# Attention logits: 64-row half-array matmuls on packed keys, with logit banks and head order rearranged

A Trainium2 kernel in raw Bass, reviewed for correctness before it was run.

## The reference

~~~python
import math
import jax
import jax.numpy as jnp
from jax import lax
import numpy as np
D_MODEL = 1024
BATCH = 1
SEQ = 256
DEPTH = 2
N_A_LAYERS = DEPTH // 2
N_B_LAYERS = DEPTH - N_A_LAYERS
N_DENSE_LAYERS = (DEPTH + 1) // 2
N_MOE_LAYERS = DEPTH // 2
HGRN_EXPAND = 128
HGRN_HEADS = D_MODEL // HGRN_EXPAND
HGRN_DK = HGRN_EXPAND
HGRN_DV = D_MODEL // HGRN_HEADS
HGRN_CHUNK = 64
SWA_HEAD_DIM = 64
SWA_Q_HEADS = D_MODEL // SWA_HEAD_DIM
SWA_KV_HEADS = 4
SWA_GROUP = SWA_Q_HEADS // SWA_KV_HEADS
WINDOW = 128
REL_BUCKETS = 32
REL_MAX_DIST = 128
D_FF_DENSE = 2816
N_EXPERTS = 8
TOP_K = 2
D_FF_EXPERT = 3584
MOE_BLOCK = 256
NORM_EPS = 1e-6
kernel_name = 'hybrid_hgrn2_swa_yoco_moe'
def rmsnorm(x, gain):
    xf = x.astype(jnp.float32)
    y = xf * lax.rsqrt(jnp.mean(xf * xf, axis=-1, keepdims=True) + NORM_EPS)
    return (y * gain.astype(jnp.float32)).astype(x.dtype)
def hgrn2_mixer(hn, w_in, lb, g_norm, w_out):
    B, S, _ = hn.shape
    nc = S // HGRN_CHUNK
    proj = hn @ w_in
    q, f_raw, i_in, o_gate = jnp.split(proj, 4, axis=-1)
    lbf = lb.astype(jnp.float32)
    f = lbf + (1.0 - lbf) * jax.nn.sigmoid(f_raw.astype(jnp.float32))
    log_f = jnp.log(f)
    k = 1.0 - f
    def to_chunks(t, d):
        return t.astype(jnp.float32).reshape(B, nc, HGRN_CHUNK, HGRN_HEADS, d).transpose(1, 0, 3, 2, 4)
    qc = to_chunks(q, HGRN_DK)
    kc = to_chunks(k, HGRN_DK)
    vc = to_chunks(i_in, HGRN_DV)
    gc = to_chunks(log_f, HGRN_DK)
    causal = jnp.tril(jnp.ones((HGRN_CHUNK, HGRN_CHUNK), dtype=bool))
    def chunk_step(state, inp):
        qt, kt, vt, gt = inp
        b = jnp.cumsum(gt, axis=2)
        rel = b[:, :, :, None, :] - b[:, :, None, :, :]
        decay = jnp.exp(jnp.where(causal[:, :, None], rel, -jnp.inf))
        scores = jnp.einsum('bhtd,bhsd,bhtsd->bhts', qt, kt, decay)
        o = scores @ vt + jnp.einsum('bhtd,bhde->bhte', qt * jnp.exp(b), state)
        b_last = b[:, :, -1:, :]
        new_state = jnp.exp(b_last[:, :, 0, :])[..., None] * state + jnp.einsum(
            'bhsd,bhse->bhde', kt * jnp.exp(b_last - b), vt)
        return new_state, o
    s0 = jnp.zeros((B, HGRN_HEADS, HGRN_DK, HGRN_DV), jnp.float32)
    _, o = lax.scan(chunk_step, s0, (qc, kc, vc, gc))
    o = o.transpose(1, 0, 3, 2, 4).reshape(B, S, HGRN_HEADS, HGRN_DV)
    o = rmsnorm(o, g_norm).reshape(B, S, HGRN_HEADS * HGRN_DV)
    o = o * jax.nn.silu(o_gate.astype(jnp.float32))
    return o.astype(hn.dtype) @ w_out
def shared_kv(h, kv_norm, kv_w, k_gain):
    B, S, _ = h.shape
    nb = S // WINDOW
    hn = rmsnorm(h, kv_norm)
    kv = hn @ kv_w
    k, v = jnp.split(kv, 2, axis=-1)
    k = rmsnorm(k.reshape(B, S, SWA_KV_HEADS, SWA_HEAD_DIM), k_gain)
    v = v.reshape(B, S, SWA_KV_HEADS, SWA_HEAD_DIM)
    def band(t):
        tp = jnp.pad(t.astype(jnp.float32), ((0, 0), (WINDOW, 0), (0, 0), (0, 0)))
        tb = tp.reshape(B, nb + 1, WINDOW, SWA_KV_HEADS, SWA_HEAD_DIM)
        return jnp.concatenate([tb[:, :-1], tb[:, 1:]], axis=2)
    return band(k), band(v)
def rel_bucket(n):
    max_exact = REL_BUCKETS // 2
    nf = jnp.maximum(n, 1).astype(jnp.float32)
    large = max_exact + (jnp.log(nf / max_exact) / math.log(REL_MAX_DIST / max_exact)
                         * (REL_BUCKETS - max_exact)).astype(jnp.int32)
    large = jnp.minimum(large, REL_BUCKETS - 1)
    return jnp.where(n < max_exact, n, large)
def swa_attention(hn, k_band, v_band, w_q, q_gain, sink, rel_bias, w_o):
    B, S, _ = hn.shape
    nb = S // WINDOW
    q = (hn @ w_q).reshape(B, S, SWA_Q_HEADS, SWA_HEAD_DIM)
    q = rmsnorm(q, q_gain)
    qb = q.astype(jnp.float32).reshape(B, nb, WINDOW, SWA_KV_HEADS, SWA_GROUP, SWA_HEAD_DIM)
    scores = jnp.einsum('bnqkgd,bnskd->bnkgqs', qb, k_band) * (SWA_HEAD_DIM ** -0.5)
    qi = jnp.arange(WINDOW)[:, None]
    kj = jnp.arange(2 * WINDOW)[None, :]
    dist = qi + WINDOW - kj
    in_win = (dist >= 0) & (dist < WINDOW)
    bias = rel_bias.astype(jnp.float32)[rel_bucket(jnp.maximum(dist, 0))]
    bias = bias.transpose(2, 0, 1).reshape(SWA_KV_HEADS, SWA_GROUP, WINDOW, 2 * WINDOW)
    first_ok = (jnp.arange(nb)[:, None] > 0) | (jnp.arange(2 * WINDOW)[None, :] >= WINDOW)
    valid = in_win[None, :, :] & first_ok[:, None, :]
    logits = jnp.where(valid[None, :, None, None], scores + bias, -jnp.inf)
    sink_l = sink.astype(jnp.float32).reshape(SWA_KV_HEADS, SWA_GROUP)[None, None, :, :, None, None]
    m = jnp.maximum(jnp.max(logits, axis=-1, keepdims=True), sink_l)
    p = jnp.exp(logits - m)
    probs = p / (jnp.sum(p, axis=-1, keepdims=True) + jnp.exp(sink_l - m))
    out = jnp.einsum('bnkgqs,bnskd->bnqkgd', probs, v_band).reshape(B, S, SWA_Q_HEADS * SWA_HEAD_DIM)
    return out.astype(hn.dtype) @ w_o
def swiglu(hn, w_gate, w_up, w_down):
    return (jax.nn.silu(hn @ w_gate) * (hn @ w_up)) @ w_down
def moe_swiglu(hn, w_router, w_gate, w_up, w_down):
    B, S, D = hn.shape
    T = B * S
    A = T * TOP_K
    xt = hn.reshape(T, D)
    logits = (xt @ w_router).astype(jnp.float32)
    top_logit, top_idx = lax.top_k(logits, TOP_K)
    gates = jax.nn.softmax(top_logit, axis=-1)
    flat_e = top_idx.reshape(A)
    flat_tok = jnp.repeat(jnp.arange(T, dtype=jnp.int32), TOP_K)
    flat_g = gates.reshape(A)
    order = jnp.argsort(flat_e, stable=True)
    s_e = flat_e[order]
    s_tok = flat_tok[order]
    s_g = flat_g[order]
    counts = jnp.bincount(flat_e, length=N_EXPERTS)
    padded = (counts + MOE_BLOCK - 1) // MOE_BLOCK * MOE_BLOCK
    pad_end = jnp.cumsum(padded)
    pad_start = pad_end - padded
    grp_start = jnp.cumsum(counts) - counts
    dest = pad_start[s_e] + jnp.arange(A) - grp_start[s_e]
    m_pad = A + N_EXPERTS * MOE_BLOCK
    n_blk = m_pad // MOE_BLOCK
    row_tok = jnp.zeros((m_pad,), jnp.int32).at[dest].set(s_tok)
    row_g = jnp.zeros((m_pad,), jnp.float32).at[dest].set(s_g)
    blk_e = jnp.minimum(jnp.searchsorted(pad_end, jnp.arange(n_blk) * MOE_BLOCK, side='right'),
                        N_EXPERTS - 1)
    xs = xt[row_tok].reshape(n_blk, MOE_BLOCK, D)
    def expert_block(args):
        xb, e = args
        hid = jax.nn.silu(xb @ w_gate[e]) * (xb @ w_up[e])
        return hid @ w_down[e]
    yb = lax.map(expert_block, (xs, blk_e)).reshape(m_pad, D)
    y = jnp.zeros((T, D), hn.dtype).at[row_tok].add(
        (yb.astype(jnp.float32) * row_g[:, None]).astype(hn.dtype))
    return y.reshape(B, S, D)
def setup_inputs(seed: int = 0) -> dict:
    key = jax.random.key(seed)
    ks = jax.random.split(key, 24)
    D = D_MODEL
    f32 = jnp.float32
    def w(k, shape, fan_in):
        return jax.random.normal(k, shape, f32) * (fan_in ** -0.5)
    def gain(k, shape):
        return 1.0 + 0.05 * jax.random.normal(k, shape, f32)
    q_width = SWA_Q_HEADS * SWA_HEAD_DIM
    kv_width = 2 * SWA_KV_HEADS * SWA_HEAD_DIM
    return {
        'x': jax.random.normal(ks[0], (BATCH, SEQ, D), f32),
        'hgrn_w_in': w(ks[1], (N_A_LAYERS, D, 4 * D), D),
        'hgrn_lb': 0.1 * jax.random.normal(ks[2], (DEPTH + 1, D), f32),
        'hgrn_gnorm': gain(ks[3], (N_A_LAYERS, HGRN_DV)),
        'hgrn_w_out': w(ks[4], (N_A_LAYERS, D, D), D),
        'swa_w_q': w(ks[5], (N_B_LAYERS, D, q_width), D),
        'swa_q_gain': gain(ks[6], (N_B_LAYERS, SWA_HEAD_DIM)),
        'swa_sink': jax.random.normal(ks[7], (N_B_LAYERS, SWA_Q_HEADS), f32),
        'swa_w_o': w(ks[8], (N_B_LAYERS, q_width, D), q_width),
        'kv_norm': gain(ks[9], (D,)),
        'kv_w': w(ks[10], (D, kv_width), D),
        'k_gain': gain(ks[11], (SWA_HEAD_DIM,)),
        'rel_bias': 0.5 * jax.random.normal(ks[12], (REL_BUCKETS, SWA_Q_HEADS), f32),
        'attn_norm': gain(ks[13], (DEPTH, D)),
        'ffn_norm': gain(ks[14], (DEPTH, D)),
        'ffn_w_gate': w(ks[15], (N_DENSE_LAYERS, D, D_FF_DENSE), D),
        'ffn_w_up': w(ks[16], (N_DENSE_LAYERS, D, D_FF_DENSE), D),
        'ffn_w_down': w(ks[17], (N_DENSE_LAYERS, D_FF_DENSE, D), D_FF_DENSE),
        'moe_router': w(ks[18], (N_MOE_LAYERS, D, N_EXPERTS), D),
        'moe_w_gate': w(ks[19], (N_MOE_LAYERS, N_EXPERTS, D, D_FF_EXPERT), D),
        'moe_w_up': w(ks[20], (N_MOE_LAYERS, N_EXPERTS, D, D_FF_EXPERT), D),
        'moe_w_down': w(ks[21], (N_MOE_LAYERS, N_EXPERTS, D_FF_EXPERT, D), D_FF_EXPERT),
    }
def reference(x, hgrn_w_in, hgrn_lb, hgrn_gnorm, hgrn_w_out, swa_w_q, swa_q_gain, swa_sink,
              swa_w_o, kv_norm, kv_w, k_gain, rel_bias, attn_norm, ffn_norm, ffn_w_gate,
              ffn_w_up, ffn_w_down, moe_router, moe_w_gate, moe_w_up, moe_w_down):
    h = x
    lb_all = jnp.cumsum(jax.nn.softmax(hgrn_lb.astype(jnp.float32), axis=0), axis=0)
    k_band = None
    v_band = None
    for l in range(DEPTH):
        hn = rmsnorm(h, attn_norm[l])
        if l < N_A_LAYERS:
            a = l
            h = h + hgrn2_mixer(hn, hgrn_w_in[a], lb_all[l], hgrn_gnorm[a], hgrn_w_out[a])
        else:
            bi = l - N_A_LAYERS
            h = h + swa_attention(hn, k_band, v_band, swa_w_q[bi], swa_q_gain[bi], swa_sink[bi],
                                  rel_bias, swa_w_o[bi])
        hn = rmsnorm(h, ffn_norm[l])
        if l % 2 == 0:
            h = h + swiglu(hn, ffn_w_gate[l // 2], ffn_w_up[l // 2], ffn_w_down[l // 2])
        else:
            h = h + moe_swiglu(hn, moe_router[l // 2], moe_w_gate[l // 2], moe_w_up[l // 2],
                               moe_w_down[l // 2])
        if l == N_A_LAYERS - 1:
            k_band, v_band = shared_kv(h, kv_norm, kv_w, k_gain)
    return h
_drawn_inputs = setup_inputs
def setup_inputs(seed=0):
    import zlib
    import numpy as np
    out = dict(_drawn_inputs(seed))
    spreads = {}
    factors = {}
    for name, (base, spread) in spreads.items():
        noise = np.random.default_rng([zlib.crc32(name.encode()), seed]).standard_normal(out[name].shape)
        drawn = base * np.exp(spread * noise) if base else spread * noise
        out[name] = jnp.asarray(drawn.astype(out[name].dtype))
    for name, factor in factors.items():
        out[name] = (out[name] * factor).astype(out[name].dtype)
    return out
~~~

## The kernel before

This version passed the check below.

Parts that the change does not touch are left out, as marked.

~~~python
import math
from contextlib import ExitStack
import numpy as np
import concourse.bass as bass
from concourse import mybir
P = 128
D = 1024
KT = D // P
T = 256
TT = T // P
HEADS, HD = 8, 128
CH = 64
NCH = T // CH
QH, KVH, AD = 16, 4, 64
GRP = QH // KVH
WIN = 128
BUCKETS, MAX_DIST = 32, 128
FF = 2816
E, FE = 8, 3584
FKT = FE // P
EPS = 1e-6
MASKED = -1e30
CW = 2048
RAW, SPLIT = 6, 3
LEAD = 2
N_IN, N_OUT, N_FF, N_DOWN, N_K, N_Q, N_V, N_O = 16, 4, 2 * FF // 256, FF // 256, 1, 4, 1, 4
C_OUT = N_IN
C_FF = C_OUT + N_OUT
C_DOWN = C_FF + N_FF
C_KV = C_DOWN + N_DOWN
C_Q = C_KV + N_K
C_V = C_Q + N_Q
C_O = C_V + N_V
C_MOE = C_O + N_O
CAP, GRPS, GTOK = 96, 3, 32
SUPERS = ((0, 512), (2048, 384))
N_UP, N_DN = 4 * KT, FE // 256
UP_RING, DN_RING = RAW + 2, 7
MAX_ITEMS = 13
ROWS = 1408
ZERO_ROW = ROWS - 1
K_ID, K_ANTI, K_TRI, K_STRICT, K_IOTA, K_HOT, K_MASK, K_END = 0, 128, 256, 640, 768, 896, 1280, 1664
K_ZERO, K_ALL = K_END, K_END + D
# ... lines 44 to 66 left out
def build_program(nc, a, out):
    f32, f32r = mybir.dt.float32, mybir.dt.float32r
    i32, u32 = mybir.dt.int32, mybir.dt.uint32
    ALU, ACT, AX = mybir.AluOpType, mybir.ActivationFunctionType, mybir.AxisListType
    MUL, ADD, SUB = ALU.mult, ALU.add, ALU.subtract
# ... lines 72 to 97 left out
    scratch = nc.dram_tensor("bias_rows", [QH, 3 * P], f32, kind="Internal").ap()
    slot_rows = nc.dram_tensor("slot_rows", [ROWS, D], f32, kind="Internal").ap()
    x_rows = slot_rows.rearrange("r (q d) -> (r q) d", q=4)
    ctx = ExitStack()
    with ctx:
        def sb(stack, name, shape, dt=f32):
            return stack.enter_context(nc.sbuf_tensor(name, shape, dt))
        def sem(name):
            return ctx.enter_context(nc.semaphore(name))
# ... lines 107 to 149 left out
        og = sb(s, "og", [P, TT, D])
        sc = sb(s, "sc", [P, 2, 3 * P])
        mid = sb(s, "mid", [P, HEADS, NCH])
        tot = sb(s, "tot", [P, HEADS, NCH])
        dec = sb(s, "dec", [P, 6, HEADS])
        s.close()
        s = ExitStack()
        mid_hi = sb(s, "mid_hi", [P, FF // P, T], f32r)
        mid_lo = sb(s, "mid_lo", [P, FF // P, T], f32r)
        ff_silu = sb(s, "ff_silu", [P, 2, 512])
        ff_hid = sb(s, "ff_hid", [P, 2, 512])
        s.close()
        s = ExitStack()
        bias_rev = sb(s, "bias_rev", [P, QH, 2 * P])
        vt = sb(s, "vt", [P, TT, 256])
        kT = sb(s, "kT", [P, 2, KVH, T])
        aqT = sb(s, "aqT", [P, QH // 2, T])
        prs = [sb(s, "pr0", [P, 12, P])]
        pTs = [sb(s, "pT0", [P, 12, P])]
        kvs = ExitStack()
        kv_hi = sb(kvs, "kv_hi", [P, KT, T], f32r)
        kv_lo = sb(kvs, "kv_lo", [P, KT, T], f32r)
        kvs.close()
        pairs = ExitStack()
        prs.append(sb(pairs, "pr1", [P, 12, P]))
        pTs.append(sb(pairs, "pT1", [P, 12, P]))
        pairs.close()
        over_kv = sb(s, "over_kv", [P, 2 * KT * T])
        kk = pTs[0][:, 0:4, :].rearrange("p (t k) c -> p t (k c)", t=TT)
        ksq = prs[0][:, 0:4, :].rearrange("p (t k) c -> p t (k c)", t=TT)
        k2 = prs[0][:, 4:12, :].rearrange("p (t g) (i e) -> p t g i e", t=TT, i=2)
        mx = sb(s, "mx", [P, KVH, TT, GRP])
        negm = sb(s, "negm", [P, KVH, TT, GRP])
        sinkd = sb(s, "sinkd", [P, KVH, TT, GRP])
        rsum = sb(s, "rsum", [P, KVH, TT, GRP])
        s.close()
        dense.close()
# ... lines 187 to 227 left out
        banks = [ctx.enter_context(nc.psum_tensor(f"bank{i}", [P, 512], f32)) for i in range(8)]
# ... lines 229 to 271 left out
        lb_exp = sem("lb_exp")
        ln_ready = sem("ln_ready")
        rel_ready = sem("rel_ready")
        exp_ready = sem("exp_ready")
        q_scaled = sem("q_scaled")
        expk_ready = sem("expk_ready")
        dec_ready = sem("dec_ready")
        decays = sem("decays")
        hgrn_ready = sem("hgrn_ready")
        keep_ready = sem("keep_ready")
        og_ready = sem("og_ready")
        y_ready = sem("y_ready")
        o_done = sem("o_done")
        sq_ready = sem("sq_ready")
        ssq_ready = sem("ssq_ready")
        keys_zeroed = sem("keys_zeroed")
        silu_ready = sem("silu_ready")
        hid_ready = sem("hid_ready")
        mid_rounded = sem("mid_rounded")
        mid_split = sem("mid_split")
        kv_out = sem("kv_out")
        logits_full = sem("logits_full")
        negm_ready = sem("negm_ready")
        exps_ready = sem("exps_ready")
        probs_ready = sem("probs_ready")
        hn_ready = sem("hn_ready")
        logit_full = sem("logit_full")
        lgT_ready = sem("lgT_ready")
        mask_ready = sem("mask_ready")
        rank_full = sem("rank_full")
        gap_ready = sem("gap_ready")
# ... lines 303 to 339 left out
        LOGIT_BANKS = ([banks[2], banks[3], banks[0]], [banks[4], banks[5], banks[1]])
        OUT_BANKS = [[banks[2], banks[3]], [banks[0], banks[4]]]
        TURN_ATT = 2 + HEADS + 4 + TT + 4 + 4 * KVH
        GROUPS = ((0, 0), (0, 1), (1, 0), (1, 1))
        FRESH_1 = [banks[4], banks[5], banks[2], banks[3]]
        FRESH_2 = {(0, 0): banks[6], (0, 1): banks[7], (1, 0): banks[4], (1, 1): banks[5]}
        LO_FFN, LO_KV, LO_Q = 4, 8, 12
        END_BANKS = [banks[1], banks[2], banks[5], banks[0]]
        TURN0 = TURN_ATT + 4
        @block.sync
        def _(sp):
# ... lines 351 to 361 left out
            for c, src in enumerate(stream):
# ... lines 363 to 365 left out
                if c == C_FF + 4:
                    rows = a["moe_router"][0].rearrange("(q m c i) e -> q m i c e", m=4, c=4, i=GTOK)
                    for m in range(4):
                        part = router[GTOK * m:GTOK * m + GTOK, :, :].rearrange("p (c q) e -> p q c e", c=4)
                        for q in range(2):
                            sp.dma_start(part[:, q], rows[q, m]).then_inc(router_loaded, 16)
                if c >= RAW:
                    sp.wait_ge(split_ready, c - RAW + 1)
# ... lines 374 to 421 left out
            for t in range(TT):
                for half in range(2):
                    cut = slice(512 * half, 512 * half + 512)
                    sp.wait_ge(combined, 2 * t + half + 1)
                    sp.dma_start(out[0][P * t:P * t + P, cut], h[:, t, cut]).then_inc(stored, 16)
            sp.wait_ge(stored, 16 * TT * 2)
        @block.gpsimd
        def _(pool):
            own = [0]
# ... lines 431 to 434 left out
            def inverse_root(i):
                pool.wait_ge(stats_ready, TT * i)
                mine = tok_rstd[:, i - 1, :]
                then(nc.gpsimd.tensor_scalar(mine, tok_sum[:, i - 1, :], 1.0 / D, EPS, MUL, ADD))
                nc.gpsimd.tensor_tensor(mine, mine, minus_half[:, :], ALU.pow).then_inc(rstd_ready, 1)
            then(nc.gpsimd.memset(minus_half[:, :], -0.5))
            inverse_root(1)
            keep = xs[:, :, :].rearrange("p t d -> p (t d)")
            then(nc.gpsimd.memset(keep, 1.0))
            nc.gpsimd.memset(keep.rearrange("p (c s) -> p c s", s=CH)[:, :, 0:1], 0.0).then_inc(keep_ready, 1)
            pool.wait_ge(proj_free, N_IN - 8)
            for t in range(TT):
                g = og[:, t, :].rearrange("p (h e) -> p h e", e=HD)
                nc.gpsimd.tensor_tensor(g, g, gnorm[:, :].unsqueeze(1).to_broadcast([P, HEADS, HD]), MUL).then_inc(og_ready, 1)
            inverse_root(2)
            inverse_root(3)
            nc.gpsimd.memset(kT[:, :, :, :].rearrange("p i g t -> p (i g t)"), 0.0).then_inc(keys_zeroed, 1)
            inverse_root(4)
            pool.wait_ge(chunk_used, C_MOE)
            nc.gpsimd.memset(yb[:, :], 0.0).then_inc(yb_ready, 1)
            pool.wait_ge(slots_ready, 1)
            pool.wait_ge(rows_zeroed, 16)
            for t in range(TT):
                for i in range(2):
                    for c in range(4):
                        pool.wait_ge(up_used, 8 * t + 4 * i + c + 1)
                        pool.sem_inc(pool_pace, 1)
                        to = bass.IndirectOffsetOnAxis(ap=slot[:, t, i, c:c + 1], axis=0)
                        nc.gpsimd.indirect_dma_start(out=x_rows, out_offset=to, in_=xs[:, t, 256 * c:256 * c + 256],
                                                     in_offset=None).then_inc(spread[t][i], 16)
            pool.wait_ge(routed, 1)
            n_before = pool.value_load(items[0:1, 17:18], min_val=E - 1, max_val=MAX_ITEMS - 1)
# ... lines 467 to 469 left out
            for t in range(TT):
                for i in range(2):
                    at = bass.IndirectOffsetOnAxis(ap=early_slot[:, t, i:i + 1], axis=0)
                    nc.gpsimd.indirect_dma_start(out=early[:, t, i, :], out_offset=None, in_=slot_rows, in_offset=at).then_inc(fetched[t][i], 16)
            for i in range(2):
                for t in range(TT):
                    pool.wait_ge(fetched[t][i], 16)
                    rows = early[:, t, i, :]
                    then(nc.gpsimd.tensor_scalar(rows, rows, gate[:, t, i:i + 1], None, MUL))
                    if i:
                        pool.wait_ge(early_added, t + 1)
                    nc.gpsimd.tensor_tensor(h[:, t, :], h[:, t, :], rows, ADD).then_inc(early_added, 1)
        @block.scalar
        def _(act):
# ... lines 484 to 495 left out
            def round_to(c_last):
                while nxt[0] <= c_last:
                    c = nxt[0]
                    round_chunk(c, c % RAW, 16 * (c // RAW + 1), c % SPLIT)
                    nxt[0] += 1
            def head_roots(at, n, width, count):
                act.wait_ge(ssq_ready, count)
                nc.scalar.activation(rstd[:, at:at + n], ssq[:, at:at + n], ACT.Sqrt, bias=eps[:, :], scale=1.0 / width).then_inc(root_ready, 1)
            def norm_stats(i, tiles=range(TT)):
                for t in tiles:
# ... lines 506 to 516 left out
            def turn_split(hi):
                for u in range(4):
                    act.wait_ge(turned, ta[0] + 1)
                    bank = turn[ta[0] % 2]
                    nc.scalar.activation(hi[:, 2 * u:2 * u + 2, :], bank[:, :].rearrange("p (k t) -> p k t", k=2),
# ... lines 522 to 542 left out
            half_chunk = lambda buf, part: buf[:, 0, 1024 * part:1024 * part + 1024]
            act.wait_ge(turn_free, 1)
            round_x((0, 1))
            act.wait_ge(first_full, 16)
# ... lines 547 to 553 left out
            act.wait_ge(lb_logit, 1)
            nc.scalar.activation(lb[:, 0:3, :], lb[:, 0:3, :], ACT.Exp).then_inc(lb_exp, 1)
            round_to(LEAD - 1)
            ta[0] += 2
            flatT = lambda buf: buf[:, :, :].rearrange("p h t -> p (h t)")
            for c in range(N_IN):
# ... lines 560 to 572 left out
                if part == 0:
                    act.wait_ge(feat_free, c + 1)
                    rows = fT[:, 2 * i:2 * i + 2, :].rearrange("p h t -> p (h t)")
                    nc.scalar.activation(rows, rows, ACT.Sigmoid).then_inc(f_sigmoid, 1)
                elif part >= 2:
                    dst = val if part == 2 else og
# ... lines 579 to 585 left out
                if c == 8:
                    act.wait_ge(rel_ready, 1)
                    nc.scalar.activation(flatT(eT), flatT(gT), ACT.Exp).then_inc(exp_ready, 1)
                if c == 10:
                    act.wait_ge(q_scaled, 1)
                    nc.scalar.activation(flatT(eT), flatT(gT), ACT.Exp, scale=-1.0).then_inc(expk_ready, 1)
                    act.wait_ge(decays, 1)
                    nc.scalar.activation(dec[:, :, :], dec[:, :, :], ACT.Exp).then_inc(dec_ready, 1)
            nc.scalar.activation(warm[:, :], eps[:, :], ACT.Sqrt)
            for i in range(2):
# ... lines 596 to 629 left out
            rows = bass.AP(tensor=scratch.tensor, offset=first.offset, ap=[[1, P], [3 * P, QH], [1, 2 * P]])
            act.dma_start(bias_rev[:, :, :], rows).then_inc(bias_loaded, 16)
            round_to(C_Q + 1)
            act.wait_ge(chunk_used, C_KV + 1)
# ... lines 634 to 642 left out
            def query_roots(half):
                for t in range(TT):
# ... lines 645 to 648 left out
                    nc.scalar.activation(xs[:, t, 512 * half:512 * half + 512], banks[2 + 2 * half + t][:, :],
                                         ACT.Square, scale=tok_rstd[:, 2, t:t + 1]).then_inc(sq_ready, 1)
                head_roots(QH * half, QH, AD, 4 + 1 + TT * (half + 1))
            round_to(C_Q + 3)
            query_roots(0)
# ... lines 654 to 657 left out
            def att_round(g):
                use = ta[0] + 4 * g + 3
                act.wait_ge(turned, use + 1)
                nc.scalar.activation(ht_hi[:, 2 * g:2 * g + 2, :],
                                     turn[use % 2][:, :].rearrange("p (k t) -> p k t", k=2), ACT.Copy).then_inc(turn_hi, 1)
            for g in range(KVH):
                if g >= 2:
                    att_round(g - 2)
                act.wait_ge(negm_ready, g + 1)
                pr = prs[g % 2]
                l = LOGIT_BANKS[g % 2]
                for hh in range(GRP):
                    nc.scalar.activation(pr[:, hh, :], l[0][:, P * hh:P * hh + P], ACT.Exp, bias=negm[:, g, 0, hh:hh + 1],
                                         accum_out=rsum[:, g, 0, hh:hh + 1])
                for hh in range(GRP):
                    ins = nc.scalar.activation(pr[:, 4 + 2 * hh:6 + 2 * hh, :].rearrange("p k c -> p (k c)"),
                                               l[1 + hh // 2][:, 256 * (hh % 2):256 * (hh % 2) + 256], ACT.Exp,
                                               bias=negm[:, g, 1, hh:hh + 1], accum_out=rsum[:, g, 1, hh:hh + 1])
                nc.scalar.activation(sinkd[:, g, :, :], sinkd[:, g, :, :], ACT.Exp).then_inc(exps_ready, 1)
                if g == 0:
                    act.wait_ge(chunk_used, C_V + 1)
                    for t in range(TT):
                        nc.scalar.activation(vt[:, t, :], banks[1][:, 256 * t:256 * t + 256], ACT.Copy,
                                             scale=tok_rstd[:, 2, t:t + 1]).then_inc(kv_out, 1)
            att_round(KVH - 2)
            round_to(C_O + 3)
            att_round(KVH - 1)
            ta[0] += 4 * KVH
            assert ta[0] == TURN_ATT
            round_to(C_MOE - 1)
            norm_stats(3)
            ta[0] += 4
            act.wait_ge(gap_ready, 1)
            nc.scalar.activation(gate[:, :, 1:2], gate[:, :, 1:2], ACT.Exp).then_inc(gap_exp, 1)
            nc.scalar.activation(warm[:, :], eps[:, :], ACT.Silu)
            assert ta[0] == TURN0 and nxt[0] == C_MOE
            act.wait_ge(routed, 1)
            n_items = act.value_load(items[0:1, 16:17], min_val=E, max_val=MAX_ITEMS)
            with act.Fori(0, n_items) as n:
                for sup, (_, w) in enumerate(SUPERS):
                    act.wait_ge(up_used, n * N_UP + (2 * sup + 1) * KT)
                    if sup:
# ... lines 700 to 712 left out
        def _(dve):
# ... lines 714 to 740 left out
            def turn_rest(hi, lo):
                for u in range(4):
                    dve.wait_ge(turn_hi, rounded[0] + 1)
                    bank = turn[td[0] % 2]
                    nc.vector.tensor_tensor(lo[:, 2 * u:2 * u + 2, :], bank[:, :].rearrange("p (k t) -> p k t", k=2),
                                            plain(hi[:, 2 * u:2 * u + 2, :]), SUB).then_inc(turn_free, 1)
                    td[0] += 1
                    rounded[0] += 1
            def turn_copy(dst, part=None):
                dve.wait_ge(turned, td[0] + 1)
                src = turn[td[0] % 2][:, :] if part is None else turn[td[0] % 2][:, 0:part]
                if len(dst.shape) == 3:
                    src = src.rearrange("p (a b) -> p a b", a=dst.shape[1])
                nc.vector.tensor_copy(dst, src).then_inc(turn_free, 1)
                td[0] += 1
            def add_part(c, done, group, bank, scale):
# ... lines 757 to 768 left out
            turn_copy(cols[:, :], 64)
            dve.wait_ge(turn_free, 1)
            def rest_x(pairs):
                for u in pairs:
# ... lines 773 to 801 left out
            def mask_scores(hd):
                dve.wait_ge(turned, td[0] + 1)
                if hd >= 2:
                    dve.wait_ge(o_done, hd - 1)
                nc.vector.tensor_tensor(sc[:, hd % 2, :], turn[td[0] % 2][:, 0:3 * P], const[:, K_TRI:K_TRI + 3 * P],
                                        MUL).then_inc(turn_free, 1)
                td[0] += 1
            flatT = lambda buf: buf[:, :, :].rearrange("p h t -> p (h t)")
# ... lines 810 to 815 left out
            for c in range(N_IN):
# ... lines 817 to 822 left out
                if c == 2:
                    dve.wait_ge(turned, td[0] + 1)
                    nc.vector.tensor_tensor(bias_row[:, :], turn[td[0] % 2][0:QH, 0:3 * P], const[0:QH, K_MASK:K_MASK + 3 * P],
                                            ADD).then_inc(bias_made, 1)
                    dve.wait_ge(bias_made, 1)
                    then(nc.vector.tensor_scalar(qgain[:, :], qgain[:, :], AD ** -0.5, None, MUL))
                    nc.vector.tensor_tensor(kgain[:, :], kgain[:, :], qgain[:, :], MUL).then_inc(turn_free, 1)
                    td[0] += 1
                if c < 4:
# ... lines 832 to 877 left out
            def head_sums(n):
                b = 2 * (n % 2) + n // 2
                dve.wait_ge(sq_ready, n + 1)
                nc.vector.tensor_reduce(ssq[:, 4 * n:4 * n + 4],
                                        eT[:, 2 * b:2 * b + 2, :].rearrange("p h t -> p (h t)").rearrange("p (n e) -> p n e", e=HD),
                                        AX.X, ADD).then_inc(ssq_ready, 1)
            for hd in range(4, HEADS):
                mask_scores(hd)
# ... lines 886 to 962 left out
            kflat = kk[:, :, :].rearrange("p t c -> p (t c)")
            nc.vector.tensor_reduce(ssq[:, 0:TT * KVH], heads(ksq[:, :, :].rearrange("p t c -> p (t c)")), AX.X, ADD).then_inc(ssq_ready, 1)
            dve.wait_ge(root_ready, 3)
            then(nc.vector.reciprocal(rstd[:, 0:TT * KVH], rstd[:, 0:TT * KVH]))
            then(nc.vector.tensor_tensor(heads(kflat), heads(kflat), rstd[:, 0:TT * KVH].unsqueeze(2).to_broadcast([P, TT * KVH, AD]), MUL))
            for i in range(2):
                nc.vector.tensor_tensor(k2[:, :, :, i, :].rearrange("p t g e -> p (t g) e"), heads(kflat),
                                        kgain[:, :].unsqueeze(1).to_broadcast([P, TT * KVH, AD]), MUL).then_inc(keys_ready, 1)
            rest_to(C_Q + 3)
            def query_sums(half):
                for t in range(TT):
                    dve.wait_ge(sq_ready, 4 + TT * half + t + 1)
                    at = QH * half + 8 * t
                    nc.vector.tensor_reduce(ssq[:, at:at + 8], heads(xs[:, t, 512 * half:512 * half + 512]), AX.X, ADD).then_inc(ssq_ready, 1)
            def query_norms(half):
                dve.wait_ge(root_ready, 4 + half)
                both = rstd[:, QH * half:QH * half + QH]
                then(nc.vector.reciprocal(both, both))
                for t in range(TT):
                    at = QH * half + 8 * t
                    part = rstd[:, at:at + 8]
                    then(nc.vector.tensor_scalar(part, part, tok_rstd[:, 2, t:t + 1], None, MUL))
                    nc.vector.tensor_tensor(heads(xs[:, t, 512 * half:512 * half + 512]), heads(banks[2 + 2 * half + t][:, :]),
                                            part.unsqueeze(2).to_broadcast([P, 8, AD]), MUL).then_inc(q_normed, 1)
            query_sums(0)
            query_norms(0)
            dve.wait_ge(keys_zeroed, 1)
            for t in range(TT):
                dve.wait_ge(turned, td[0] + 1)
                for i in range(2):
                    rows = slice(AD * i, AD * i + AD)
                    ins = nc.vector.tensor_copy(kT[rows, i, :, P * t:P * t + P],
                                                turn[td[0] % 2][rows, :].rearrange("p (g c) -> p g c", g=KVH))
                ins.then_inc(turn_free, 1)
                td[0] += 1
            for t in range(TT):
                turn_copy(aqT[:, 0:4, P * t:P * t + P])
            rest_to(C_O)
            query_sums(1)
            query_norms(1)
            def largest(g):
                l = LOGIT_BANKS[g % 2]
                dve.wait_ge(logits_full, 3 * g + 1)
                then(nc.vector.reduce_max(mx[:, g, 0, :], l[0][:, :].rearrange("p (h k) -> p h k", h=4), axis=AX.X))
                for i in range(2):
                    dve.wait_ge(logits_full, 3 * g + 2 + i)
                    then(nc.vector.reduce_max(mx[:, g, 1, 2 * i:2 * i + 2], l[1 + i][:, :].rearrange("p (h k) -> p h k", h=2), axis=AX.X))
                snk = sink[:, GRP * g:GRP * g + GRP].unsqueeze(1).to_broadcast([P, TT, GRP])
                then(nc.vector.tensor_tensor(mx[:, g, :, :], mx[:, g, :, :], snk, ALU.max))
                nc.vector.tensor_tensor(sinkd[:, g, :, :], snk, mx[:, g, :, :], SUB)
                nc.vector.tensor_scalar(negm[:, g, :, :], mx[:, g, :, :], -1.0, None, MUL).then_inc(negm_ready, 1)
            def normalise(g):
                pr = prs[g % 2]
                dve.wait_ge(exps_ready, g + 1)
                then(nc.vector.tensor_tensor(rsum[:, g, :, :], rsum[:, g, :, :], sinkd[:, g, :, :], ADD))
                then(nc.vector.reciprocal(rsum[:, g, :, :], rsum[:, g, :, :]))
                nc.vector.tensor_tensor(pr[:, 0:4, :], pr[:, 0:4, :], rsum[:, g, 0, :].unsqueeze(2).to_broadcast([P, 4, P]),
                                        MUL).then_inc(probs_ready, 1)
                p1 = pr[:, 4:12, :].rearrange("p (h k) c -> p h (k c)", k=2)
                nc.vector.tensor_tensor(p1, p1, rsum[:, g, 1, :].unsqueeze(2).to_broadcast([P, 4, 2 * P]), MUL).then_inc(probs_ready, 1)
            def att_rest(g):
                dve.wait_ge(turn_hi, rounded[0] + 1)
                nc.vector.tensor_tensor(ht_lo[:, 2 * g:2 * g + 2, :], turn[td[0] % 2][:, :].rearrange("p (k t) -> p k t", k=2),
                                        plain(ht_hi[:, 2 * g:2 * g + 2, :]), SUB).then_inc(turn_free, 1)
                rounded[0] += 1
                td[0] += 1
            largest(0)
            for t in range(TT):
                turn_copy(aqT[:, 4:8, P * t:P * t + P])
            rest_to(C_O + 1)
            normalise(0)
            largest(1)
            for g in range(KVH):
                if g == KVH - 1:
                    rest_to(C_O + 2)
# ... lines 1038 to 1169 left out
        def _(pe):
            tp = [0]
            ident = const[:, K_ID:K_ID + P]
            def product(dst, st, mv, first, last):
                nc.tensor.matmul(dst, st[0], mv[0], start=first, stop=False)
                nc.tensor.matmul(dst, st[0], mv[1], start=False, stop=False)
                return nc.tensor.matmul(dst, st[1], mv[0], start=False, stop=last)
            def turn_bank():
                if tp[0] >= 2:
                    pe.wait_ge(turn_free, tp[0] - 1)
                bank = turn[tp[0] % 2]
                tp[0] += 1
                return bank
            def turn_rows(rows, quarters=range(4)):
                for u in quarters:
                    bank = turn_bank()
                    for k in range(2):
                        for t in range(TT):
                            kt = 2 * u + k
                            ins = nc.tensor.transpose(bank[:, 256 * k + P * t:256 * k + P * t + P],
                                                      rows(t)[:, P * kt:P * kt + P], ident)
                    ins.then_inc(turned, 1)
            def turn_fresh(t, half, at):
                pe.wait_ge(h_part, at + 2 * t + half + 1)
                bank = FRESH_2[(t, half)]
                for k in range(4):
# ... lines 1196 to 1204 left out
            def split_since(since, kt):
                if since is not None and kt % 2 == 0:
                    pe.wait_ge(turn_free, since + kt // 2 + 1)
            def to_features(c, bank, hi, lo, fresh=None):
                if c > 0:
# ... lines 1210 to 1223 left out
                ins.then_inc(chunk_used, 1)
            def to_rows(c, width, kts, k0, n_k, hi, lo, dst, since=None, tell=False, fresh=None, then_turn=None):
                pe.wait_ge(split_ready, c + 1)
                wh, wl = split_view(w_hi, c, width), split_view(w_lo, c, width)
# ... lines 1228 to 1252 left out
            pe.wait_ge(vecs_loaded, 16 * 4)
            nc.tensor.transpose(turn_bank()[:, 0:64], vecs[:, :], const[0:64, K_ID:K_ID + 64]).then_inc(turned, 1)
            for t in range(TT):
                pe.wait_ge(x_loaded[t], 16)
# ... lines 1257 to 1273 left out
            for c in range(14):
# ... lines 1275 to 1277 left out
                if c == 1:
                    pe.wait_ge(consts_loaded, 16)
                    pe.wait_ge(params_loaded, 16 * 7)
                    nc.tensor.matmul(turn_bank()[0:QH, 0:3 * P], rel[:, :], const[0:BUCKETS, K_HOT:K_HOT + 3 * P],
                                     start=True, stop=True).then_inc(turned, 1)
            pe.wait_ge(hgrn_ready, 1)
            def scores(hd):
# ... lines 1285 to 1295 left out
                whole(0, P + CH, CH, key(2), later(2, 3, 1))
                whole(CH, P, P, key(3), qT[:, hd, P:T]).then_inc(turned, 1)
            def readout(hd):
                pe.wait_ge(turn_free, score_use[hd])
                at = HD * (hd % 4)
                d0 = banks[hd // 4][:, at:at + HD]
# ... lines 1302 to 1305 left out
                nc.tensor.matmul(d1, s_[:, 2 * P:3 * P], v0, start=True, stop=False)
                nc.tensor.matmul(d1, s_[:, P:2 * P], v1, start=False, stop=True).then_inc(o_done, 1)
            score_use = []
            scores(0)
# ... lines 1310 to 1324 left out
            for i in range(N_OUT):
                to_rows(C_OUT + i, D, 2, 2 * i, KT, ht_hi, ht_lo, lambda t, q: banks[2 * t + q][:, :], since, "parts",
                        then_turn=0 if i == N_OUT - 1 else None)
            for b in range(FF // 256):
                if b >= 2:
                    pe.wait_ge(hid_ready, b - 1)
                for i in range(2):
                    to_features(C_FF + 2 * b + i, banks[2 * (b % 2) + i], ht_hi, ht_lo,
                                {0: LO_FFN + 3, 4: LO_FFN + 4} if b + i == 0 else None)
                    if b + i == 0:
                        spread_row(1)
            down_bank = [[banks[4], banks[5]], [banks[2], banks[3]]]
            for i in range(N_DOWN):
                pe.wait_ge(mid_split, i + 1)
                to_rows(C_DOWN + i, D, 2, 2 * i, FF // P, mid_hi, mid_lo, lambda t, q: down_bank[t][q][:, :], None, "parts",
                        then_turn=4 if i == N_DOWN - 1 else None)
            logit_banks = ((0, 0, GRP), (1, 0, 2), (1, 2, GRP))
            def biases(g, b):
                t, first, last = logit_banks[b]
                nc.tensor.matmul(LOGIT_BANKS[g % 2][b][:, :], const[:, K_ANTI:K_ANTI + P],
                                 bias_rev[:, GRP * g + first:GRP * g + last, 2 * P - P * (t + 1):2 * P],
                                 start=True, stop=False)
            two_tiles = lambda bank: lambda t, q: bank[:, 256 * t:256 * t + 256]
            def queries(i):
                half, part = divmod(i, 2)
                to_rows(C_Q + i, 512, 4, 4 * part, KT, ht_hi, ht_lo, lambda t, q: banks[2 + 2 * half + t][:, :], None, "tile",
                        fresh={(t, 0): LO_Q + 2 * t + part + 1 for t in range(TT)} if half == 0 else None)
            queries_turned = []
            def turn_queries(half):
                for t in range(TT):
                    pe.wait_ge(q_normed, TT * half + t + 1)
                    bank = turn_bank()
                    for k in range(4):
                        ins = nc.tensor.transpose(bank[:, P * k:P * k + P], xs[:, t, P * (4 * half + k):P * (4 * half + k) + P], ident)
                    ins.then_inc(turned, 1)
                queries_turned.append(tp[0])
            to_rows(C_KV, 256, KT, 0, KT, kv_hi, kv_lo, two_tiles(banks[0]),
                    fresh={(t, 4 * half): LO_KV + 2 * t + half + 1 for t, half in GROUPS})
            for i in range(N_Q - 1):
                queries(i)
            pe.wait_ge(keys_ready, 2)
            for t in range(TT):
                bank = turn_bank()
                for g in range(KVH):
                    ins = nc.tensor.transpose(bank[:, P * g:P * g + P], k2[:, t, g, :, :].rearrange("p i e -> p (i e)"), ident)
                ins.then_inc(turned, 1)
            turn_queries(0)
            queries(N_Q - 1)
            def logits(g):
                if g >= 2:
                    pe.wait_ge(exps_ready, g - 1)
                for b, (t, first, last) in enumerate(logit_banks):
                    seen = P * (t + 1)
                    if b == 2 and g < 2:
                        pe.wait_ge(kv_out, (2 + g) * TT)
                    biases(g, b)
                    if g % 2 == 0:
                        pe.wait_ge(turn_free, queries_turned[g // 2] - (TT - 1 - t))
                    for hh in range(first, last):
                        head = GRP * g + hh
                        ins = nc.tensor.matmul(LOGIT_BANKS[g % 2][b][:, seen * (hh - first):seen * (hh - first) + seen],
                                               aqT[:, head // 2, P * t:P * t + P], kT[:, hh % 2, g, 0:seen],
                                               start=False, stop=hh == last - 1)
                    ins.then_inc(logits_full, 1)
            def turn_probs(g):
                for u in range(3):
                    bank = turn_bank()
                    pe.wait_ge(probs_ready, 2 * g + (1 if u == 0 else 2))
                    for k in range(4):
                        ins = nc.tensor.transpose(bank[:, P * k:P * k + P], prs[g % 2][:, 4 * u + k, :], ident)
                    ins.then_inc(turned, 1)
                return tp[0]
            def attend(g, turned_by):
                pT = pTs[g % 2]
                pe.wait_ge(turn_free, turned_by)
                bank = turn_bank()
                for hh in range(GRP):
                    row, at = AD * (hh % 2), 256 * (hh // 2)
                    v = [vt[:, t, AD * g:AD * g + AD] for t in range(TT)]
                    d = bank[row:row + AD, at:at + 2 * P]
                    nc.tensor.matmul(d[:, 0:P], v[0], pT[:, hh, :], start=True, stop=True)
                    nc.tensor.matmul(d[:, P:2 * P], v[0], pT[:, 4 + 2 * hh, :], start=True, stop=False)
                    ins = nc.tensor.matmul(d[:, P:2 * P], v[1], pT[:, 5 + 2 * hh, :], start=False, stop=True)
                ins.then_inc(turned, 1)
            pe.wait_ge(bias_loaded, 16)
            logits(0)
# ... lines 1411 to 1414 left out
            def project_out(i):
                pe.wait_ge(turn_free, attended[i])
                to_rows(C_O + i, D, 2, 2 * i, KT, ht_hi, ht_lo, lambda t, q: OUT_BANKS[t][q][:, :], None, "parts")
            for g in range(KVH):
# ... lines 1419 to 1425 left out
                if g == KVH - 2:
                    pe.wait_ge(exps_ready, KVH)
                    project_out(0)
            assert tp[0] == TURN_ATT
# ... lines 1430 to 1432 left out
            for u in range(4 + 1):
# ... lines 1434 to 1436 left out
                if u >= 1:
                    pe.wait_ge(turn_free, since + u)
                    if u == 1:
                        pe.wait_ge(router_loaded, 16 * 8)
# ... lines 1441 to 1455 left out
            nc.tensor.matmul(r[2], every, m[0], start=True, stop=False)
            nc.tensor.matmul(r[2], every, m[1], start=False, stop=True).then_inc(rank_full, 1)
            def gather(j):
                for t in range(TT):
# ... lines 1460 to 1515 left out
            for t in range(TT):
                for half in range(2):
                    nc.tensor.matmul(END_BANKS[2 * t + half][:, :], end_selT[:, P * t:P * t + P], yb[:, 512 * half:512 * half + 512],
                                     start=True, stop=True).then_inc(end_full, 1)
_INS = ["x", "hgrn_w_in", "hgrn_lb", "hgrn_gnorm", "hgrn_w_out", "swa_w_q", "swa_q_gain", "swa_sink", "swa_w_o",
        "kv_norm", "kv_w", "k_gain", "rel_bias", "attn_norm", "ffn_norm", "ffn_w_gate", "ffn_w_up", "ffn_w_down",
        "moe_router", "moe_w_gate", "moe_w_up", "moe_w_down"]
def kernel(**inputs):
# ... lines 1524 to 1528 left out
    aps = {name: nc.dram_tensor(f"in_{name}", v.shape, mybir.dt.from_np(v.dtype), kind="ExternalInput").ap()
           for name, v in arrays.items()}
    out = nc.dram_tensor("out", (1, T, D), mybir.dt.float32, kind="ExternalOutput").ap()
# ... lines 1532 to 1535 left out
~~~

## The change

The keys were stored twice with the unused half zeroed, so that every head's logit matmul ran over all 128 rows. The change stores both copies of the keys stacked in one `kT` tile and contracts each head over its own 64 partitions, so that even and odd heads sit in different row groups of the array and can overlap. The heads are reordered and the second query tile's banks are split by head parity, so that neighbouring matmuls from different row groups write different PSUM banks. The zeroing of `kT` and its semaphore are dropped.

~~~diff
--- before.py
+++ after.py
@@ -161,9 +161,9 @@
         s.close()
         s = ExitStack()
         bias_rev = sb(s, "bias_rev", [P, QH, 2 * P])
         vt = sb(s, "vt", [P, TT, 256])
-        kT = sb(s, "kT", [P, 2, KVH, T])
+        kT = sb(s, "kT", [P, KVH, T])
         aqT = sb(s, "aqT", [P, QH // 2, T])
         prs = [sb(s, "pr0", [P, 12, P])]
         pTs = [sb(s, "pT0", [P, 12, P])]
         kvs = ExitStack()
@@ -283,9 +283,8 @@
         y_ready = sem("y_ready")
         o_done = sem("o_done")
         sq_ready = sem("sq_ready")
         ssq_ready = sem("ssq_ready")
-        keys_zeroed = sem("keys_zeroed")
         silu_ready = sem("silu_ready")
         hid_ready = sem("hid_ready")
         mid_rounded = sem("mid_rounded")
         mid_split = sem("mid_split")
@@ -447,9 +446,8 @@
                 g = og[:, t, :].rearrange("p (h e) -> p h e", e=HD)
                 nc.gpsimd.tensor_tensor(g, g, gnorm[:, :].unsqueeze(1).to_broadcast([P, HEADS, HD]), MUL).then_inc(og_ready, 1)
             inverse_root(2)
             inverse_root(3)
-            nc.gpsimd.memset(kT[:, :, :, :].rearrange("p i g t -> p (i g t)"), 0.0).then_inc(keys_zeroed, 1)
             inverse_root(4)
             pool.wait_ge(chunk_used, C_MOE)
             nc.gpsimd.memset(yb[:, :], 0.0).then_inc(yb_ready, 1)
             pool.wait_ge(slots_ready, 1)
@@ -670,9 +668,9 @@
                     nc.scalar.activation(pr[:, hh, :], l[0][:, P * hh:P * hh + P], ACT.Exp, bias=negm[:, g, 0, hh:hh + 1],
                                          accum_out=rsum[:, g, 0, hh:hh + 1])
                 for hh in range(GRP):
                     ins = nc.scalar.activation(pr[:, 4 + 2 * hh:6 + 2 * hh, :].rearrange("p k c -> p (k c)"),
-                                               l[1 + hh // 2][:, 256 * (hh % 2):256 * (hh % 2) + 256], ACT.Exp,
+                                               l[1 + hh % 2][:, 256 * (hh // 2):256 * (hh // 2) + 256], ACT.Exp,
                                                bias=negm[:, g, 1, hh:hh + 1], accum_out=rsum[:, g, 1, hh:hh + 1])
                 nc.scalar.activation(sinkd[:, g, :, :], sinkd[:, g, :, :], ACT.Exp).then_inc(exps_ready, 1)
                 if g == 0:
                     act.wait_ge(chunk_used, C_V + 1)
@@ -985,29 +983,22 @@
                     nc.vector.tensor_tensor(heads(xs[:, t, 512 * half:512 * half + 512]), heads(banks[2 + 2 * half + t][:, :]),
                                             part.unsqueeze(2).to_broadcast([P, 8, AD]), MUL).then_inc(q_normed, 1)
             query_sums(0)
             query_norms(0)
-            dve.wait_ge(keys_zeroed, 1)
-            for t in range(TT):
-                dve.wait_ge(turned, td[0] + 1)
-                for i in range(2):
-                    rows = slice(AD * i, AD * i + AD)
-                    ins = nc.vector.tensor_copy(kT[rows, i, :, P * t:P * t + P],
-                                                turn[td[0] % 2][rows, :].rearrange("p (g c) -> p g c", g=KVH))
-                ins.then_inc(turn_free, 1)
-                td[0] += 1
+            for t in range(TT):
+                turn_copy(kT[:, :, P * t:P * t + P])
             for t in range(TT):
                 turn_copy(aqT[:, 0:4, P * t:P * t + P])
             rest_to(C_O)
             query_sums(1)
             query_norms(1)
             def largest(g):
                 l = LOGIT_BANKS[g % 2]
-                dve.wait_ge(logits_full, 3 * g + 1)
+                for i in (1, 0):
+                    dve.wait_ge(logits_full, 3 * g + 2 - i)
+                    then(nc.vector.reduce_max(mx[:, g, 1, i:GRP:2], l[1 + i][:, :].rearrange("p (h k) -> p h k", h=2), axis=AX.X))
+                dve.wait_ge(logits_full, 3 * g + 3)
                 then(nc.vector.reduce_max(mx[:, g, 0, :], l[0][:, :].rearrange("p (h k) -> p h k", h=4), axis=AX.X))
-                for i in range(2):
-                    dve.wait_ge(logits_full, 3 * g + 2 + i)
-                    then(nc.vector.reduce_max(mx[:, g, 1, 2 * i:2 * i + 2], l[1 + i][:, :].rearrange("p (h k) -> p h k", h=2), axis=AX.X))
                 snk = sink[:, GRP * g:GRP * g + GRP].unsqueeze(1).to_broadcast([P, TT, GRP])
                 then(nc.vector.tensor_tensor(mx[:, g, :, :], mx[:, g, :, :], snk, ALU.max))
                 nc.vector.tensor_tensor(sinkd[:, g, :, :], snk, mx[:, g, :, :], SUB)
                 nc.vector.tensor_scalar(negm[:, g, :, :], mx[:, g, :, :], -1.0, None, MUL).then_inc(negm_ready, 1)
@@ -1337,13 +1328,13 @@
             for i in range(N_DOWN):
                 pe.wait_ge(mid_split, i + 1)
                 to_rows(C_DOWN + i, D, 2, 2 * i, FF // P, mid_hi, mid_lo, lambda t, q: down_bank[t][q][:, :], None, "parts",
                         then_turn=4 if i == N_DOWN - 1 else None)
-            logit_banks = ((0, 0, GRP), (1, 0, 2), (1, 2, GRP))
+            logit_banks = ((0, slice(0, GRP)), (1, slice(0, GRP, 2)), (1, slice(1, GRP, 2)))
             def biases(g, b):
-                t, first, last = logit_banks[b]
+                t, heads = logit_banks[b]
                 nc.tensor.matmul(LOGIT_BANKS[g % 2][b][:, :], const[:, K_ANTI:K_ANTI + P],
-                                 bias_rev[:, GRP * g + first:GRP * g + last, 2 * P - P * (t + 1):2 * P],
+                                 bias_rev[:, GRP * g:GRP * g + GRP, :][:, heads, 2 * P - P * (t + 1):2 * P],
                                  start=True, stop=False)
             two_tiles = lambda bank: lambda t, q: bank[:, 256 * t:256 * t + 256]
             def queries(i):
                 half, part = divmod(i, 2)
@@ -1372,21 +1363,30 @@
             queries(N_Q - 1)
             def logits(g):
                 if g >= 2:
                     pe.wait_ge(exps_ready, g - 1)
-                for b, (t, first, last) in enumerate(logit_banks):
-                    seen = P * (t + 1)
+                for b in range(3):
                     if b == 2 and g < 2:
                         pe.wait_ge(kv_out, (2 + g) * TT)
                     biases(g, b)
-                    if g % 2 == 0:
-                        pe.wait_ge(turn_free, queries_turned[g // 2] - (TT - 1 - t))
-                    for hh in range(first, last):
-                        head = GRP * g + hh
-                        ins = nc.tensor.matmul(LOGIT_BANKS[g % 2][b][:, seen * (hh - first):seen * (hh - first) + seen],
-                                               aqT[:, head // 2, P * t:P * t + P], kT[:, hh % 2, g, 0:seen],
-                                               start=False, stop=hh == last - 1)
-                    ins.then_inc(logits_full, 1)
+                if g % 2 == 0:
+                    pe.wait_ge(turn_free, queries_turned[g // 2])
+                def one_head(t, hh, told):
+                    head, seen = GRP * g + hh, P * (t + 1)
+                    rows = slice(AD * (hh % 2), AD * (hh % 2) + AD)
+                    bank, at = (0, P * hh) if t == 0 else (1 + hh % 2, 2 * P * (hh // 2))
+                    ins = nc.tensor.matmul(LOGIT_BANKS[g % 2][bank][:, at:at + seen], aqT[rows, head // 2, P * t:P * t + P],
+                                           kT[rows, g, 0:seen], start=False, stop=told)
+                    if told:
+                        ins.then_inc(logits_full, 1)
+                one_head(0, 0, False)
+                one_head(1, 1, False)
+                one_head(0, 2, False)
+                one_head(1, 3, True)
+                one_head(1, 0, False)
+                one_head(0, 1, False)
+                one_head(1, 2, True)
+                one_head(0, 3, True)
             def turn_probs(g):
                 for u in range(3):
                     bank = turn_bank()
                     pe.wait_ge(probs_ready, 2 * g + (1 if u == 0 else 2))
~~~

## The check

The check is the build for the chip, then a run in the instruction-level simulator with its race detector on. The run must end, and the outputs must be finite and agree with the reference within bounds. The ways it can end:

A. it passes
B. a data race: two accesses to the same memory (SBUF, PSUM or DRAM) that nothing orders, a PSUM bank conflict among them
C. a semaphore race: a wait that different increments can meet, or an increment or clear that is not ordered with a wait and can change what the wait sees
D. deadlock or hang: instructions wait on each other for ever, whether the build finds the cycle, the simulator stops, or the run times out
E. NaN or inf turns up in an output or on the way
F. wrong values: finite, but they differ from the reference by more than the check allows
G. a read of memory that was never written or still holds another tile's data, or an access out of bounds
H. the build refuses the kernel: no space, an operand or instruction that the hardware rules do not allow, or a check of the builder such as low-precision accumulation
I. the chip stops the program with an error

## The review, before the run

**Key layout.** `k2[:, t, g, :, :]` holds two copies of each key, so its transpose gives `(i e)` on 128 partitions. `turn_copy(kT[:, :, P * t:P * t + P])` sees a three-dimensional destination with `a=4` and copies the whole bank. Every element of `kT` is written, so dropping the memset leaves nothing unwritten. `aqT[rows, head // 2, ...]` with `rows` at `AD * (hh % 2)` picks the right head, because `4 * g + hh` has the parity of `hh`. Both operands start at partition 0 or 64 and agree.

**Bank layout.** For tile 1, `one_head` writes bank `1 + hh % 2` at column `256 * (hh // 2)`.
- The biases use `slice(0, GRP, 2)` and `slice(1, GRP, 2)`, that is heads 0,2 and 1,3.
- The exponential reads `l[1 + hh % 2][:, 256 * (hh // 2)...]`.
- The maximum goes to `mx[:, g, 1, i:GRP:2]`.
- All of these agree. Tile 0 stays at `P * hh` in bank 0.

**Accumulation.** Each bank gets one `start=True` bias over all 512 columns, then heads with `start=False`. The last head into each bank carries `stop`: (1,3) for bank 2, (1,2) for bank 1, (0,3) for bank 0.

**`logits_full`.** There are three increments per group, in the order bank 2, bank 1, bank 0. `largest` waits for `3g+1` before `l[2]`, `3g+2` before `l[1]` and `3g+3` before `l[0]`. This is consistent for all four groups, and PE alone increments it.

**`turn_free`.** The old key copy gave one increment per `t`, and `turn_copy` also gives one. `td` advances by two either way. The wait on `queries_turned[g // 2]` covers both query tiles, and the earlier key copies by DVE order. Groups 1 and 3 inherit it.

**Deadlock.** All three biases now precede every head, so `kv_out >= 4` and `kv_out >= 6` are met before any logit is announced. The value 6 comes from ACT's `vt` copies after group 0's exponentials. Those need `logits(0)` and chunk `C_V`, never `logits(1)`. The old code also needed that value inside `logits(1)`.

**Bank reuse.** Banks 2 and 3 are released by the `q_normed` waits in `turn_queries(0)`. Banks 0 and 1 are released by `kv_out`. Later groups wait on `exps_ready >= g - 1`. Issuing the biases earlier crosses no needed wait.

**Row groups in one bank.** The Trainium skill's PSUM page says that two row tiles writing one bank and quadrant together collide. Neighbours in the new order go to banks 0,2,0,2,1,0,1,0, so no adjacent pair shares a bank. Bank 0 passes from even (0,2) to odd (0,1). In between, (1,3) occupies the odd rows for 256 columns, and (1,0) follows (0,2) on the even rows. The handover is therefore ordered by the array itself. A detector that demanded a semaphore here would object.

**Shifted addresses.** `kT` shrinks from 8 KB to 4 KB per partition, so everything after it moves down.
- `kv_hi` goes from 46–54 KB to 42–50 KB and now covers `mid_lo[:, 20:22, :]` (42–44 KB), which the last down-projection chunk reads.
- Both have 1 KB rows, so `kv_hi[:, 0:2, tile t]` lands exactly on `mid_lo[:, 20:22, tile t]`.
- `kv_hi` is written only after `turn_fresh`, which waits for `h_part` in tile-major order. PE should have finished a tile's reads by then, unless a transpose is issued between the two halves of one tile. That code is not shown.
- `kv_lo` now covers 2 KB of `ff_hid`, which is dead before the last `mid_split`.
- `pr1`/`pT1` keep their place relative to `kv_hi`.
- MoE prefetch into this region is not shown.

**Build.** The `1:4:2` slices must count two elements. A 64-row fp32 matmul at partition 64 is a legal tile. Numerics only lose additions of zero.

**Least trusted place:** the moved overlay of `kv_hi` on `mid_lo`, followed by the bank 0 handover between row groups.

A 75%, B 12%, C 1%, D 3%, E 1%, F 3%, G 1%, H 3%, I 1%.

Forecast: A

## The result

The version failed with a data race.

~~~text
PsumBankConflict: PSUM bank conflict (core 0): PE WRITE(bank2) and the earlier PE WRITE(bank2) both use PSUM bank 2, partitions 0-31, and nothing orders them: the earlier instruction is PE instruction #2508 and engine PE is only synchronized with PE instructions through #2478. PSUM collision: two Tensor Engine matmuls from different row tiles (stationary operands at SBUF partitions 0 and 64, tiling mode 64x128) write the same PSUM bank quadrant (partitions 0-127 and 0-127) without ordering. The PE array runs different row tiles of one tiling mode concurrently; on trn2 this is NRT error 1004 (PSUM_COLLISION) at 4 or more fp32 columns per matmul and silently wrong sums at 1-2 columns. Order the two with a semaphore wait, or put them on different banks. (neuron-cc's scheduler fences such pairs, in a pass concourse does not run; Tile serializes the accesses to each PSUM bank.)
Prior Instruction I-4905 :  PE Matmult out=[dt.float32@bank2_set+256:[[512, 128], [1, 128]]] in=[dt.float32@kT_set:[[1024, 64], [1, 128]], dt.float32@aqT_set+256:[[2048, 64], [1, 128]]] start_tensor_calc=False stop_tensor_calc=False tile_size=(64, 128) tile_position=(0, 0) 
Current Instruction I-4908 :  PE Matmult out=[dt.float32@bank2_set+128:[[512, 128], [1, 128]]] in=[dt.float32@kT_set+65536:[[1024, 64], [1, 128]], dt.float32@aqT_set+131072:[[2048, 64], [1, 128]]] start_tensor_calc=False stop_tensor_calc=False tile_size=(64, 128) tile_position=(64, 0) 
~~~

## The repair

A later version passed the same check. Against the failing version:

~~~diff
--- before.py
+++ after.py
@@ -284,18 +284,19 @@
         o_done = sem("o_done")
         sq_ready = sem("sq_ready")
         ssq_ready = sem("ssq_ready")
         silu_ready = sem("silu_ready")
         hid_ready = sem("hid_ready")
         mid_rounded = sem("mid_rounded")
         mid_split = sem("mid_split")
         kv_out = sem("kv_out")
         logits_full = sem("logits_full")
+        even_rows = sem("even_rows")
         negm_ready = sem("negm_ready")
         exps_ready = sem("exps_ready")
         probs_ready = sem("probs_ready")
         hn_ready = sem("hn_ready")
         logit_full = sem("logit_full")
         lgT_ready = sem("lgT_ready")
         mask_ready = sem("mask_ready")
         rank_full = sem("rank_full")
         gap_ready = sem("gap_ready")
@@ -1364,34 +1365,35 @@
             def logits(g):
                 if g >= 2:
                     pe.wait_ge(exps_ready, g - 1)
                 for b in range(3):
                     if b == 2 and g < 2:
                         pe.wait_ge(kv_out, (2 + g) * TT)
                     biases(g, b)
                 if g % 2 == 0:
                     pe.wait_ge(turn_free, queries_turned[g // 2])
-                def one_head(t, hh, told):
+                def one_head(t, hh, told, by):
                     head, seen = GRP * g + hh, P * (t + 1)
                     rows = slice(AD * (hh % 2), AD * (hh % 2) + AD)
                     bank, at = (0, P * hh) if t == 0 else (1 + hh % 2, 2 * P * (hh // 2))
                     ins = nc.tensor.matmul(LOGIT_BANKS[g % 2][bank][:, at:at + seen], aqT[rows, head // 2, P * t:P * t + P],
                                            kT[rows, g, 0:seen], start=False, stop=told)
-                    if told:
-                        ins.then_inc(logits_full, 1)
-                one_head(0, 0, False)
-                one_head(1, 1, False)
-                one_head(0, 2, False)
-                one_head(1, 3, True)
-                one_head(1, 0, False)
-                one_head(0, 1, False)
-                one_head(1, 2, True)
-                one_head(0, 3, True)
+                    if by is not None:
+                        ins.then_inc(by, 1)
+                one_head(0, 0, False, None)
+                one_head(1, 1, False, None)
+                one_head(0, 2, False, even_rows)
+                one_head(1, 3, True, logits_full)
+                one_head(1, 0, False, None)
+                pe.wait_ge(even_rows, g + 1)
+                one_head(0, 1, False, None)
+                one_head(1, 2, True, logits_full)
+                one_head(0, 3, True, logits_full)
             def turn_probs(g):
                 for u in range(3):
                     bank = turn_bank()
                     pe.wait_ge(probs_ready, 2 * g + (1 if u == 0 else 2))
                     for k in range(4):
                         ins = nc.tensor.transpose(bank[:, P * k:P * k + P], prs[g % 2][:, 4 * u + k, :], ident)
                     ins.then_inc(turned, 1)
                 return tp[0]
             def attend(g, turned_by):
~~~

## Which parts matter

Each of these was run through the same check:

- only the part of the repair at lines 293 to 293 (from `negm_ready = sem("negm_ready")`) of the failing version: failed with a data race, as before

## Why

**The fault.** The change turns each head's logit product from a 128-row matmul into a 64-row one. `rows = slice(AD * (hh % 2), AD * (hh % 2) + AD)` puts even heads on SBUF partitions 0–63 and odd heads on 64–127. These are two row tiles of the array, which may run at the same time.

Tile 1's outputs were separated to match: `1 + hh % 2` gives even heads one bank and odd heads another. Tile 0's were not. `(0, P * hh) if t == 0` sends all four heads of both parities into one bank at different columns. All outputs span partitions 0–127, so all four quadrants are shared.

In the version before, every head contracted over 128 rows, with the unused half of `kT` zeroed. The logit heads used no row tiles, so heads sharing a bank raised nothing.

**The two instructions.** The message decodes exactly.
- The earlier one writes `bank2_set+256` from `kT_set` and `aqT_set+256`. Bank 2 is `LOGIT_BANKS[0][0]`, column 256 is `P * 2`, and offset 256 in `aqT` is `head // 2 == 1`. This is group 0, `one_head(0, 2, False)`, tile position (0, 0).
- The current one writes `bank2_set+128`, and its operands start at partition 64. Column 128 is `P * 1`. This is group 0, `one_head(0, 1, False)`, tile position (64, 0).

The names I-4905 and I-4908 are three apart, which fits the calls `(1, 3)` and `(1, 0)` standing between them.

**Why nothing orders them.** In group 0 the last wait PE passes before the eight calls is `pe.wait_ge(turn_free, queries_turned[g // 2])`. No wait stands among the calls, so no semaphore can tell PE that one of these matmuls has finished. Program order alone is not accepted between writes from different row tiles of one tiling mode into one bank and quadrant. The message does not identify #2478, and that is not needed.

The same eight calls run for every group, so the code has the same gap in all four. Only the first report is shown.

**The repair.** `one_head(0, 2, False, even_rows)` raises a semaphore when the last even head of tile 0 completes. `pe.wait_ge(even_rows, g + 1)` stands before `one_head(0, 1, ...)`, the first odd head into that bank. There is one increment per call of `logits`, so group g waits for g + 1.

The wait also covers the group's other mixed pairs in the bank. `(0, 0)` precedes `(0, 2)` on the same rows, and matmuls complete in program order. `(0, 3)` follows `(0, 1)` behind the same wait. Tile 1's banks each hold one parity and need nothing.

This is a real ordering and not a silencing, because the increment sits on the producing matmul and fires at its completion. The new parameter `by` exists because `(0, 2)` must signal without being a `stop` matmul. The wait stands after `one_head(1, 0, ...)`, which writes a different bank, so that call need not be held back.

**Which parts matter.** Only the declaration `even_rows = sem("even_rows")` was run alone, and it failed as before. The edits in `logits` are therefore needed; the increment and the wait were not run apart from each other, and both use the semaphore that the declaration supplies. The repair leaves the `kT` size, the overlay addresses and the bank map alone, and it passed, so none of these was a second fault under this check.

**Not settled.** Whether the two matmuls would really write in the same cycle is not shown.

## On a chip

The class of fault is real: the Trainium skill's PSUM page reports that two TensorE writes from different row tiles of one tiling mode into one bank and quadrant raise error 1004 at four or more fp32 columns, and the tool says the same. Whether this pair would collide is not shown, since two 256-column matmuls are issued between them and could keep them apart in time; the kernel has no wait that guarantees it.

## The review in hindsight

The review found the exact place and the right rule, then judged the place safe and listed it second among those it trusted least. The step that went wrong is "The handover is therefore ordered by the array itself", resting on "no adjacent pair shares a bank" and on the columns that `(1, 3)` streams in between.

Adjacency is not the rule. Writes from different row tiles of one tiling mode into one bank and quadrant need an ordering, however many matmuls stand between them. That `(1, 3)` and `(1, 0)` delay `(0, 1)` long enough is a timing estimate, and it was not worked out in cycles. The PSUM page the review cites says that the hardware does not arbitrate and that software must synchronise such writes.

The code showed the gap before any run: `(0, P * hh) if t == 0` puts both parities in one bank, and there is no `wait_ge` between `one_head(0, 2, False)` and `one_head(0, 1, False)`. The review even wrote that "A detector that demanded a semaphore here would object", and the check has a race detector on. That sentence should have moved the forecast to B, which got 12%.

The place it trusted least, the `kv_hi` overlay, is unchanged in the version that passed. The checks on layout, `logits_full` counts and deadlock stand.

## What to carry to other kernels

When a matmul is cut from 128 contraction rows to half-array row tiles, list for each PSUM bank which row tiles write it. Where a bank has more than one, look for a wait by PE or an explicit drain, before the first write of the next row tile, from which it follows that the last write of the one before is complete. Issue order and unrelated matmuls in between do not satisfy the check. Here an increment on the last even-row matmul into the bank, with a wait by PE itself before the first odd-row one, passed the check.
